# A change to a kernel

A Trainium2 kernel in raw Bass. Each change is traced through the code before it is run; then its result is given, and at the end why.

## The inputs

From the reference program:

~~~python
D_MODEL = 1024
BATCH = 1
SEQ = 256
DEPTH = 1
MIX_WIDTH = D_MODEL
MLA_WIDTH = MIX_WIDTH // 2
RET_WIDTH = MIX_WIDTH - MLA_WIDTH
MLA_HEADS = 4
MLA_NOPE_DIM = 128
MLA_ROPE_DIM = 64
MLA_QK_DIM = MLA_NOPE_DIM + MLA_ROPE_DIM
MLA_V_DIM = MLA_WIDTH // MLA_HEADS
MLA_Q_RANK = 256
MLA_KV_RANK = 128
Q_BLOCK = 128
RET_HEADS = 4
RET_HEAD_DIM = RET_WIDTH // RET_HEADS
RET_CHUNK = 128
MEM_TOKENS = 256
CROSS_HEADS = 4
CROSS_HEAD_DIM = D_MODEL // CROSS_HEADS
N_GROUPS = 4
EXPERTS_PER_GROUP = 8
N_EXPERTS = N_GROUPS * EXPERTS_PER_GROUP
TOP_K = 2
EXPERT_FF = 256
ROPE_BASE = 10000.0
EPS = 1e-6
NEG_INF = -1e30
IN_SPLITS = (MLA_Q_RANK, MLA_KV_RANK, MLA_ROPE_DIM, RET_WIDTH, RET_WIDTH, RET_WIDTH, RET_WIDTH)
IN_COLS = sum(IN_SPLITS)
D_RNN = D_MODEL
RG_HEADS = 4
RG_BLOCK = D_RNN // RG_HEADS
RG_C = 8.0
CONV4_WIDTH = 4
D_CONV = D_MODEL
CONV3_WIDTH = 3
D_FF = ((8 * D_MODEL + 3 * 256 - 1) // (3 * 256)) * 256
PLE_DIM = 256
W_IN = sum(IN_SPLITS_2)
def setup_inputs(seed=0):
    out = dict(first_inputs(seed))
    for name, value in second_inputs(seed + 1).items():
        if name != "x":
            out[name + "_2"] = value
    return out
def setup_inputs(seed=0):
    import zlib
    import numpy as np
    out = dict(_drawn_inputs(seed))
    spreads = {}
    factors = {'mla_q_norm_g': 7.698,
     'mla_kv_norm_g': 8.0,
     'mla_q_qk_g': 8.0,
     'mla_k_qk_g': 8.0,
     'ret_gn_g': 12.741,
     'cross_norm_g': 8.0,
     'mem_norm_g': 4.609,
     'cross_q_qk_g': 4.7,
     'cross_k_qk_g': 5.085,
     'b_rg_r_2': 200.0,
     'b_rg_i_2': 200.0,
     'g_ple_2': 200.0,
     'moe_norm_g': 8.0,
     'router_b_group': 8.0,
     'router_b_expert': 8.0,
     'g_mix_2': 8.0,
     'conv4_b_2': 64.0,
     'w_rg_r_2': 64.0,
     'w_rg_i_2': 38.0,
     'lru_lambda_2': 50.064,
     'g_ffn_2': 47.667,
     'p_2': 8.0,
     'conv4_w_2': 8.0,
     'w_ple_gate_2': 8.0,
     'w_ple_2': 8.0}
    for name, (base, spread) in spreads.items():
        noise = np.random.default_rng([zlib.crc32(name.encode()), seed]).standard_normal(out[name].shape)
        drawn = base * np.exp(spread * noise) if base else spread * noise
        out[name] = __import__('jax').numpy.asarray(drawn.astype(out[name].dtype))
    for name, factor in factors.items():
        out[name] = (out[name] * factor).astype(out[name].dtype)
    return out
~~~

## The kernel

This version passes the check below. Parts that the changes do not touch are left out, as marked.

~~~python
from contextlib import ExitStack
import numpy as np
import concourse.bass as bass
from concourse import mybir
F32 = mybir.dt.float32
F32R = mybir.dt.float32r
I32 = mybir.dt.int32
ALU = mybir.AluOpType
ACT = mybir.ActivationFunctionType
AX = mybir.AxisListType.X
P = 128
D = 1024
T = 2
KD = D // P
# ... lines 15 to 17 left out
HEADS = 4
NOPE, ROPE, QK = 128, 64, 192
CROSS = 256
GROUPS, PER_GROUP = 4, 8
EXPERTS = GROUPS * PER_GROUP
# ... lines 23 to 29 left out
    ident = np.eye(P, dtype=np.float32)
    i = np.arange(P)
    mask = np.zeros((P, 2 * P), np.float32)
# ... lines 33 to 49 left out
def two_pi_parts():
    left, parts = 2 * np.pi, []
    for _ in range(3):
        unit = 2.0 ** (np.floor(np.log2(left)) - 7)
# ... lines 54 to 59 left out
def program(nc, a, out, ctx):
    def sb(name, shape, dt=F32):
        return ctx.enter_context(nc.sbuf_tensor(name, shape, dt))
    sems = {}
    def sem(name):
        if name not in sems:
            sems[name] = ctx.enter_context(nc.semaphore(name))
        return sems[name]
# ... lines 68 to 73 left out
    xT_hi = sb("xT_hi", [P, KD, 2 * P], F32R)
    xT_lo = sb("xT_lo", [P, KD, 2 * P], F32R)
# ... lines 76 to 80 left out
    ident = const[:, 0:P]
    mask = const[:, P:3 * P]
# ... lines 83 to 88 left out
    MEM_G, ATTN_G, CROSS_G, MOE_G, MIX_G, FFN_G, PLE_G = range(7)
    qn_g = sb("qn_g", [P, 2])
    kvn_g = sb("kvn_g", [P, 1])
    nope_g = sb("nope_g", [P, 2])
    rope_g = sb("rope_g", [P, 2, ROPE])
# ... lines 94 to 102 stand in the diff
    vec_in = sb("vec_in", [VEC_ROWS, P])
    vec = sb("vec", [P, VEC_ROWS])
    conv4_w = vec[:, 0:4 * KD]
    conv3_w = vec[:, 4 * KD:7 * KD]
    conv4_b, half_br, half_bi, lam = (vec[:, (7 + n) * KD:(8 + n) * KD] for n in range(4))
    softplus2 = sb("softplus2", [P, KD])
    sums, inverse, rstd, half_rstd = (sb(n, [P, T]) for n in ("sums", "inverse", "rstd", "half_rstd"))
    ffn_scale = sb("ffn_scale", [P, T])
    q_scale = sb("q_scale", [P, T * HEADS])
    head_sums, head_inv, head_rstd = (sb(n, [P, 16]) for n in ("head_sums", "head_inv", "head_rstd"))
# ... lines 113 to 115 left out
    gn_inv, gn_rstd = sb("gn_inv", [P, T * HEADS]), sb("gn_rstd", [P, T * HEADS])
    top, neg_top, exp_sum, exp_inv = (sb(n, [P, 2 * T * HEADS]) for n in ("top", "neg_top", "exp_sum", "exp_inv"))
    logits = sb("logits", [P, T, GROUPS + EXPERTS])
# ... lines 119 to 121 left out
    lam_t = sb("lam_t", [P, 6, KD])
    half = sb("half", [P, 1])
    eps_col, warm = sb("eps_col", [P, 1]), sb("warm", [P, 1])
# ... lines 125 to 130 stand in the diff
    taken = [0]
    def part(words):
        at = taken[0]
# ... lines 134 to 140 left out
    q_mla = share1[:, 0:T * 768].rearrange("p (t h d) -> p t h d", t=T, h=HEADS)
    scores = share1[:, 0:1536]
    q_cross = share1.rearrange("p (t n) -> p t n", t=T)
    share2 = part(2048)
    k_mla = share2[:, 0:1536].rearrange("p (t h d) -> p t h d", t=T, h=HEADS)
# ... lines 146 to 151 left out
    r_gate = r_q.rearrange("p (t n) -> p t n", t=T)
# ... lines 153 to 158 left out
    qT_n, qT_r, kT_n, kT_r = (turned[:, n * 1024:(n + 1) * 1024].rearrange("p (h t) -> p h t", h=HEADS) for n in range(4))
# ... lines 160 to 162 left out
    qk_r = [xs[:, :, 256 * w:256 * w + 256].rearrange("p t (h d) -> p t h d", h=HEADS) for w in (0, 1)]
# ... lines 164 to 169 left out
    y_sq, y_in, y_tanh, c_in, q_inv, decay_a, u_in, states, gr_tanh, gc_tanh, merged = (
        rb(n, [P, 512]) for n in ("y_sq", "y_in", "y_tanh", "c_in", "q_inv", "decay_a", "u_in", "states", "gr_tanh",
                                  "gc_tanh", "merged"))
    rx, conv3, r_tanh, tau, i_tanh, root_tau = (
        rb(n, [P, 2, 256]) for n in ("rx", "conv3", "r_tanh", "tau", "i_tanh", "root_tau"))
# ... lines 175 to 188 left out
    rank = eb("rank", [P, T + 1, GROUPS])
# ... lines 190 to 199 left out
    before = []
# ... lines 201 to 207 left out
    U_RK, U_RV, U_UQ = U_RQ + 2, U_RQ + 4, U_RQ + 6
    before.append((a["mla_w_uq"][0].rearrange("(p k) n -> p (k n)", k=2), 1536))
    before.append((a["mla_w_ukv"][0], 1024))
    U_UKV, U_RG = U_UQ + 1, U_UQ + 2
    before += [columns(w_in, 448 + 512 * 3, 512, h) for h in range(2)]
    U_OUT = len(before)
    U_CQ, U_CO = U_OUT + 4, U_OUT + 8
    for w in ("w_out", "cross_w_q", "cross_w_o"):
        for c in range(2):
# ... lines 217 to 224 stand in the diff
    U_PLE = U_FFN + 3 * STEPS_FFN
    U_END = U_PLE + 5
# ... lines 227 to 241 left out
    class Stream:
        def __init__(self, prefix):
            self.landed = [sem(f"{prefix}weights_landed{s}") for s in range(RING)]
            self.hi_ready, self.lo_ready = sem(prefix + "w_hi_ready"), sem(prefix + "w_lo_ready")
            self.unit_done = sem(prefix + "unit_done")
    main, over = Stream(""), Stream("over_")
    hi_ready, lo_ready, unit_done = main.hi_ready, main.lo_ready, main.unit_done
# ... lines 249 to 253 left out
        dst = stage[:, s, 0:cols]
# ... lines 255 to 257 left out
    def split_hi(act, cols, u0, per=0, i=0, st=main):
        s = u0 % RING
        act.wait_ge(st.landed[s], slot_uses(u0, per, i))
        if u0 >= RING:
            act.wait_ge(st.unit_done, count(u0 - RING + 1, per, i))
        nc.scalar.activation(w_hi[:, s, 0:cols], stage[:, s, 0:cols], ACT.Copy).then_inc(st.hi_ready, 1)
    def split_lo(dve, cols, u0, per=0, i=0, st=main):
        s = u0 % RING
        dve.wait_ge(st.hi_ready, count(u0 + 1, per, i))
        nc.vector.tensor_tensor(w_lo[:, s, 0:cols], stage[:, s, 0:cols], w_hi[:, s, 0:cols].bitcast(F32),
                                ALU.subtract).then_inc(st.lo_ready, 1)
    products = ([f"mem{n}" for n in range(4)] + ["vec"] + [f"kc{n}" for n in range(4)]
                + [f"attn{n}" for n in range(4)]
                + ["cq", "ckv", "rq0", "rq1", "rk0", "rk1", "rs0", "rs1", "rs2", "ro0", "ro1"]
                + [f"{w}{n}" for w in ("qn", "qr", "kn", "kr") for n in (0, 1)]
# ... lines 273 to 279 stand in the diff
    filled = [sem(f"bank{b}_filled") for b in range(4, 8)]
    freed = [sem(f"bank{b}_freed") for b in range(4, 8)]
    def to_fill(pe, name):
        b, g = where[name]
        if g:
            pe.wait_ge(freed[b - 4], g)
        return bank[b]
    def fills(ins, name):
        ins.then_inc(filled[where[name][0] - 4], 1)
    def product(eng, name):
        b, g = where[name]
        eng.wait_ge(filled[b - 4], g + 1)
        return bank[b]
    def frees(ins, name):
        ins.then_inc(freed[where[name][0] - 4], 1)
    def been_read(eng, name):
        b, g = where[name]
        eng.wait_ge(freed[b - 4], g + 1)
# ... lines 298 to 305 left out
    small_loads += [
# ... lines 307 to 313 left out
        (kvn_g[:], a["mla_kv_norm_g"][0].rearrange("(p k) -> p k", k=1)),
# ... lines 315 to 322 stand in the diff
        small_loads.append((rope_g[:, n], a[g][:, NOPE:QK].to_broadcast([P, ROPE])))
    for n, g in enumerate(("cross_q_qk_g", "cross_k_qk_g")):
# ... lines 325 to 329 left out
    (C_K, C_V, C_LAT, C_RQ, C_RK, C_RV, C_UQ, C_UKV, C_RG, C_OUT, C_CQ, C_CO, C_OUT2, C_PLE, C_GATE) = (
        0, 2, 4, 5, 6, 7, 8, 10, 12, 13, 15, 17, 19, 21, 23)
    def pair(c):
        return bank[2 * (c % 2):2 * (c % 2) + 2]
    signalled = [c for c in range(C_GATE + 2) if not (C_OUT <= c < C_CQ or C_CO <= c < C_PLE)]
    def chunk_read(eng, c):
        eng.wait_ge(chunk_freed[c % 2], sum(d % 2 == c % 2 for d in signalled if d <= c))
    def flat3(v):
        return v.rearrange("p k t -> p (k t)")
    NORMS = ("mem", "attn", "crossq", "moe", "mix", "ffn", "ple", "final")
    TURNED = ("mem", "attn", "cat", "crossq", "catc", "moe", "mix", "ffn", "ple")
    def high_ready(eng, name, n):
        eng.wait_ge(sem("xT_hi"), 4 * TURNED.index(name) + n)
# ... lines 343 to 372 left out
    def routing(dve, then):
        tt, ts, stt = nc.vector.tensor_tensor, nc.vector.tensor_scalar, nc.vector.scalar_tensor_tensor
# ... lines 375 to 382 left out
        def first_of_largest(dst, src, best, n, signal=None):
# ... lines 384 to 392 left out
                then(tt(dst, dst, over(best, n), ALU.is_equal))
# ... lines 394 to 400 stand in the diff
        biased, group_hot = scratch(1, GROUPS), scratch(2, GROUPS)
        largest(best, g_logit)
        then(tt(diffs[:, :, 0:GROUPS], g_logit, over(best, GROUPS), ALU.subtract))
# ... lines 404 to 410 left out
        tt(diffs[:, :, GROUPS:], mine, over(best, PER_GROUP), ALU.subtract).then_inc(sem("route_diffs"), 1)
# ... lines 412 to 418 left out
        frees(nc.vector.tensor_copy(rank[:].rearrange("p t g -> p (t g)"), product(dve, "rank")[:, 0:(T + 1) * GROUPS]), "rank")
# ... lines 420 to 492 left out
        for n, unit in enumerate(middle):
# ... lines 494 to 498 left out
        for n, unit in enumerate(last):
# ... lines 500 to 509 left out
        for dst, src in small_loads:
# ... lines 511 to 517 left out
    def _(act):
        for dst, src in first_loads:
            act.dma_start(dst, src).then_inc(sem("first_loaded"), 16)
        chain = [0]
        def then(ins):
            chain[0] += 1
            ins.then_inc(sem("act_chain"), 1)
            act.wait_ge(sem("act_chain"), chain[0])
        split = [0]
        def splits_to(u):
            while split[0] < u:
                split_hi(act, cols_of(split[0]), split[0])
                split[0] += 1
        def root(dst, src, inverse_ready, n=1):
            act.wait_ge(sem(inverse_ready), n)
            return nc.scalar.activation(dst, src, ACT.Sqrt)
# ... lines 534 to 556 left out
                ins.then_inc(sem("xT_hi"), 1)
# ... lines 558 to 568 left out
        def copy_to(dst, name, rows=P, **kw):
            b = product(act, name)
            n = int(np.prod(dst.shape[1:]))
            src = b[0:rows, 0:n]
            if len(dst.shape) == 3:
                src = src.rearrange("p (k n) -> p k n", k=dst.shape[1])
            return nc.scalar.activation(dst, src, ACT.Copy, **kw)
# ... lines 576 to 592 left out
            nc.scalar.activation(r_hi[:], r_w[:], ACT.Copy).then_inc(sem("router_hi"), 1)
# ... lines 594 to 633 left out
        def wide_copy(c, u, dst, name=None):
# ... lines 635 to 653 left out
        act.wait_ge(unit_done, U_UQ + 1)
        for c in range(2):
# ... lines 656 to 658 left out
            ins.then_inc(chunk_freed[(C_UQ + c) % 2], 1)
        splits_to(U_RG + 2)
        act.wait_ge(unit_done, U_UKV + 1)
# ... lines 662 to 667 left out
        chunk_read(act, C_UKV)
        chunk_read(act, C_UKV + 1)
# ... lines 670 to 690 stand in the diff
        for n in range(3):
            frees(copy_to(probsT[:, 512 * n:512 * n + 512], f"pT{n}"), f"pT{n}")
# ... lines 693 to 708 left out
        root(head_rstd[:, 0:8], head_inv[:, 0:8], "qc_inverse").then_inc(sem("qc_rstd"), 1)
# ... lines 710 to 719 left out
        for n in range(4):
            frees(copy_to(c_probsT[:, n // 2, 2 * (n % 2):2 * (n % 2) + 2], f"cp{n}"), f"cp{n}")
        high_parts("catc", None)
        splits_to(U_MOE + 2)
# ... lines 724 to 733 stand in the diff
            def tanhs(e):
                act.wait_ge(unit_done, up_done(base, e))
                for t in range(T):
                    nc.scalar.activation(silu_t[:, t], bank[4 + t][:, 0:FF], ACT.Tanh, scale=scale_of(t)).then_inc(sem(name + "_tanh"), 1)
            def high(e):
                act.wait_ge(sem(name + "_turned"), e + 1)
                nc.scalar.activation(aT_hi[:].rearrange("p k t -> p (k t)"), bank[6][:, :], ACT.Copy).then_inc(sem(name + "_aT_hi"), 1)
# ... lines 741 to 754 left out
        def experts(name, st, base, groups):
            for k in range(KD):
                act.wait_ge(sem(name + "_gathered"), k + 1)
                gain = norm_g[:, MOE_G, k:k + 1]
# ... lines 759 to 779 left out
            def step(g, j):
# ... lines 781 to 790 left out
                if j == 4:
                    act.wait_ge(sem(name + "_banks_free"), (groups + 1) // 2)
                    nc.scalar.activation(token_now[:], token_of[:, bass.ds(g, 1)].rearrange("p g t -> p (g t)").bitcast(F32),
                                         ACT.Copy).then_inc(sem(name + "_token_now"), 1)
# ... lines 795 to 803 left out
        with act.If(overflow(act) > 0):
            act.wait_ge(unit_done, U_HEADS)
# ... lines 806 to 812 left out
        nc.scalar.activation(xs[:, 0], x[:, 0], ACT.Copy, scale=rstd[:, 0:1]).then_inc(sem("mix_scaled"), 1)
        high_parts("mix", MIX_G)
        with act.Fori(0, HEADS) as h:
            def unit(j):
                split_hi(act, 512 if j in (RG_R, RG_I) else SLOT, U_HEADS + j, UNITS_HEAD, h)
            def done(j):
                act.wait_ge(unit_done, h * UNITS_HEAD + (U_HEADS + j + 1))
            def blocks(b):
                return b[:, :].rearrange("p (f t) -> p f t", f=2)
# ... lines 822 to 854 stand in the diff
            done(G_R)
            nc.scalar.activation(gr_tanh[:], bank[5][:, :], ACT.Tanh, scale=0.5).then_inc(sem("gr_tanh"), 1)
            split_hi(act, SLOT, U_HEADS + 10, UNITS_HEAD, h)
            done(G_C)
            nc.scalar.activation(gc_tanh[:], bank[6][:, :], ACT.Tanh, scale=0.5).then_inc(sem("gc_tanh"), 1)
            act.wait_ge(sem("merged"), h + 1)
            nc.scalar.activation(flat3(mT_hi[:])[:, bass.ds(h * 512, 512)], merged[:], ACT.Copy, scale=0.5).then_inc(sem("mT_hi"), 1)
# ... lines 862 to 864 left out
        act.wait_ge(sem("norm_half"), NORMS.index("ffn") + 1)
# ... lines 866 to 868 left out
        copy_to(aT_hi[:], "pT").then_inc(sem("pT_hi"), 1)
        norm(x, [("x_ffn", 4)], "ple", PLE_G)
        act.wait_ge(sem("norm_half"), NORMS.index("ple") + 1)
        act.wait_ge(unit_done, U_PLE + 1)
# ... lines 873 to 876 left out
        for c in range(2):
            splits_to(min(U_END, U_PLE + 2 * c + 5))
            act.wait_ge(unit_done, U_PLE + 2 * c + 3)
            for t in range(T):
                ins = nc.scalar.activation(ple_gate[:, t, 512 * c:512 * c + 512], pair(C_GATE + c)[t][:, :], ACT.Tanh,
                                           scale=half_rstd[:, t:t + 1])
# ... lines 883 to 885 left out
    def _(dve):
        chain = [0]
        def then(ins):
            chain[0] += 1
            ins.then_inc(sem("dve_chain"), 1)
            dve.wait_ge(sem("dve_chain"), chain[0])
        split = [0]
        def splits_to(u):
            while split[0] < u:
                split_lo(dve, cols_of(split[0]), split[0])
                split[0] += 1
        tt, ts, stt = nc.vector.tensor_tensor, nc.vector.tensor_scalar, nc.vector.scalar_tensor_tensor
# ... lines 898 to 922 left out
            ts(half_rstd[:], rstd[:], 0.5, None, ALU.mult).then_inc(sem("norm_half"), 1)
# ... lines 924 to 927 left out
        def rope(src, dst, lo, hi, ta, tb):
            n = hi - lo
            cos, sin = (trig[:, w, :, lo:hi].unsqueeze(2).to_broadcast([P, T, HEADS, n]) for w in (0, 1))
            x1, x2 = src[:, :, :, 0:n], src[:, :, :, n:2 * n]
            tt(dst[:, :, :, 0:n], x1, cos, ALU.mult)
            tt(ta, x2, sin, ALU.mult)
            tt(dst[:, :, :, n:2 * n], x2, cos, ALU.mult)
            then(tt(tb, x1, sin, ALU.mult))
            tt(dst[:, :, :, 0:n], dst[:, :, :, 0:n], ta, ALU.subtract)
            return tt(dst[:, :, :, n:2 * n], dst[:, :, :, n:2 * n], tb, ALU.add)
        def heads4(v, d):
            return v.rearrange("p (t h d) -> p t h d", t=T, d=d)
        tmp_a, tmp_b = silu_t[:].rearrange("p t f -> p (t f)"), silu_g[:].rearrange("p t f -> p (t f)")
# ... lines 941 to 949 left out
        for m in range(8):
            part_ = k_cross[:, m // 4, 256 * (m % 4):256 * (m % 4) + 256]
# ... lines 952 to 960 left out
        for piece in two_pi_parts():
            then(stt(angle[:, 0], angle[:, 3], -piece, angle[:, 0], ALU.mult, ALU.add))
        ts(angle[:, 0], angle[:, 0], PI_BELOW, -PI_BELOW, ALU.min, ALU.max).then_inc(sem("angles"), 1)
# ... lines 964 to 987 stand in the diff
        dve.wait_ge(sem("lat_sums"), 1)
        ts(lat_inv[:, 0:2], lat_sums[:, 0:2], 1.0 / 256, EPS, ALU.mult, ALU.add)
        then(ts(lat_inv[:, 2:4], lat_sums[:, 2:4], 1.0 / 128, EPS, ALU.mult, ALU.add))
        nc.vector.reciprocal(lat_inv[:], lat_inv[:]).then_inc(sem("lat_inverse"), 1)
# ... lines 992 to 1005 left out
        rope(heads4(r_q, 128), heads4(rot_q, 128), 32, 96, heads4(tmp_a, 64), heads4(tmp_b, 64)).then_inc(sem("rot_ready"), 1)
# ... lines 1007 to 1009 left out
        rope(heads4(r_k, 128), heads4(rot_k, 128), 32, 96, heads4(tmp_a, 64), heads4(tmp_b, 64)).then_inc(sem("rot_ready"), 1)
# ... lines 1011 to 1014 left out
        splits_to(U_RG + 2)
        for n in range(2):
            b = product(dve, f"rs{n}")
# ... lines 1018 to 1024 stand in the diff
                ins = nc.vector.bn_stats(gn_stats[:, 4 * t + h], b[:, 128 * h:128 * h + 128])
        then(ins)
        for m in range(T * HEADS):
            ins = nc.vector.bn_aggr(gn_mv[:, m], gn_stats[:, m])
# ... lines 1029 to 1047 stand in the diff
            for h in range(HEADS):
                m = 4 * t + h
# ... lines 1050 to 1056 stand in the diff
        for t in range(T):
            dve.wait_ge(sem("rg_tanh"), t + 1)
            ins = stt(r_gate[:, t], r_gate[:, t], 1.0, pair(C_RG)[t][:, :], ALU.add, ALU.mult)
        ins.then_inc(chunk_freed[C_RG % 2], 1)
# ... lines 1061 to 1078 stand in the diff
            b = product(dve, f"o{t}")
            ins = tt(xs[:, t, 0:512].rearrange("p (h d) -> p h d", h=HEADS), b[:, :].rearrange("p (h d) -> p h d", h=HEADS),
                     exp_inv[:, 4 * t:4 * t + 4].unsqueeze(2).to_broadcast([P, HEADS, P]), ALU.mult)
            frees(ins, f"o{t}")
        low_parts("cat", None)
        def add_chunk(c, chunk, u, signal):
            dve.wait_ge(unit_done, u + 2 * c + 2)
# ... lines 1086 to 1089 left out
        splits_to(U_CQ + 1)
        add_chunk(0, C_OUT, U_OUT, "x_attn")
# ... lines 1092 to 1097 stand in the diff
            b = product(dve, f"qc{n}")
            for j in range(2):
                ins = ts(q_crossT[:, 2 * n + j], b[:, 256 * j:256 * j + 256], cqk_g[:, 0, j:j + 1], None, ALU.mult)
# ... lines 1101 to 1122 left out
        add_chunk(1, C_CO, U_CO, "x_cross")
        norm([("x_cross", 2)], "moe", MOE_G)
# ... lines 1125 to 1130 stand in the diff
                for t in range(T):
                    dve.wait_ge(sem(name + "_tanh"), e * 2 + (t + 1))
                    stt(silu_g[:, t], silu_t[:, t], 1.0, bank[4 + t][:, 0:FF], ALU.add, ALU.mult).then_inc(sem(name + "_silu"), 1)
# ... lines 1134 to 1137 left out
            def low(e):
                dve.wait_ge(sem(name + "_aT_hi"), e + 1)
                tt(flat3(aT_lo[:]), bank[6][:, :], flat3(aT_hi[:]).bitcast(F32), ALU.subtract).then_inc(sem(name + "_aT_lo"), 1)
# ... lines 1141 to 1154 left out
        def add_down(last_unit, signal):
            dve.wait_ge(unit_done, last_unit + 1)
# ... lines 1157 to 1159 left out
        def experts(name, st, base, groups, signal):
            for k in range(KD):
                dve.wait_ge(sem(name + "_xg_hi"), k + 1)
                gain = norm_g[:, MOE_G, k:k + 1]
# ... lines 1164 to 1227 left out
        ts(xs[:, 1], x[:, 1], rstd[:, 1:2], None, ALU.mult).then_inc(sem("mix_scaled"), 1)
# ... lines 1229 to 1235 left out
        with dve.Fori(0, HEADS) as h:
            links = [0]
            def link(ins):
                links[0] += 1
                ins.then_inc(sem("head_chain"), 1)
                dve.wait_ge(sem("head_chain"), h * HEAD_LINKS + links[0])
            def unit(j):
                split_lo(dve, 512 if j in (RG_R, RG_I) else SLOT, U_HEADS + j, UNITS_HEAD, h)
            def done(j):
                dve.wait_ge(unit_done, h * UNITS_HEAD + (U_HEADS + j + 1))
# ... lines 1246 to 1249 left out
            for f in range(2):
                ins = ts(rx[:, f], xpad[:, f, 0:256], col(conv4_w, 0, f), col(conv4_b, 0, f), ALU.mult, ALU.add)
            for tap in range(1, 4):
                link(ins)
# ... lines 1254 to 1276 stand in the diff
               c_in[:].rearrange("p (f t) -> p f t", f=2), ALU.mult).then_inc(sem("cx_read"), 1)
            dve.wait_ge(sem("cx_read"), h + 1)
            for f in range(2):
                ins = ts(conv3[:, f], cpad[:, f, 0:256], col(conv3_w, 0, f), None, ALU.mult)
            for tap in range(1, 3):
                link(ins)
# ... lines 1283 to 1288 stand in the diff
            tt(y_conv, bank[4][:, :], y_conv, ALU.mult).then_inc(sem("b_read"), 1)
            dve.wait_ge(sem("i_tanh"), h * 2 + 2)
# ... lines 1291 to 1305 left out
            stt(merged[:], y_in[:], 0.5, y_conv, ALU.mult, ALU.add).then_inc(sem("merged"), 1)
            dve.wait_ge(sem("mT_hi"), h + 1)
            stt(flat3(mT_lo[:])[:, bass.ds(h * 512, 512)], merged[:], 0.5,
                flat3(mT_hi[:])[:, bass.ds(h * 512, 512)].bitcast(F32), ALU.mult, ALU.subtract).then_inc(sem("mT_lo"), 1)
# ... lines 1310 to 1316 left out
        dve.wait_ge(sem("norm_half"), NORMS.index("ffn") + 1)
# ... lines 1318 to 1339 left out
    def _(pe):
        mm = nc.tensor.matmul
        def three(o, k_hi, k_lo, v_hi, v_lo, start, stop):
            mm(o, k_hi, v_hi, start=start, stop=False)
            mm(o, k_hi, v_lo, start=False, stop=False)
            return mm(o, k_lo, v_hi, start=False, stop=stop)
        def transpose(o, src):
            return nc.tensor.transpose(o, src, ident)
# ... lines 1348 to 1350 left out
        def wide_unit(u, c, h, cols, th, tl, xt=None):
            s = u % RING
            pe.wait_ge(lo_ready, u + 1)
            for k in range(4):
                if xt is not None and k % 2 == 0:
                    been_read(pe, f"{xt}{2 * h + k // 2}")
                for t in range(T):
                    kk, at = 4 * h + k, cols * k
                    ins = three(pair(c)[t][:, 0:cols], th[:, kk, P * t:P * t + P], tl[:, kk, P * t:P * t + P],
                                w_hi[:, s, at:at + cols], w_lo[:, s, at:at + cols], start=kk == 0, stop=kk == KD - 1)
            ins.then_inc(unit_done, 1)
# ... lines 1362 to 1376 left out
        def turn_tiles(name, src_of, n=2):
            for i in range(n):
                b = to_fill(pe, f"{name}{i}")
                for j in range(2):
                    for t in range(T):
                        src = src_of(2 * i + j, t)
                        ins = transpose(b[0:src.shape[1], 256 * j + P * t:256 * j + P * t + P], src)
                fills(ins, f"{name}{i}")
# ... lines 1385 to 1413 left out
        for c in range(2):
            chunk_free(C_UQ + c)
            for k in range(2):
                for t in range(T):
                    at = 768 * k + 384 * c
# ... lines 1419 to 1432 left out
        ins.then_inc(unit_done, 1)
# ... lines 1434 to 1450 left out
        for t in range(T):
            b = to_fill(pe, f"ro{t}")
            for h in range(HEADS):
                o = b[:, P * h:P * h + P]
                ins = mm(o, r_s0[:, h, P * t:P * t + P], r_v[:, 0, P * h:P * h + P], start=True, stop=t == 0)
# ... lines 1456 to 1466 stand in the diff
        def score(o, h, q, keys):
            mm(o, qT_n[:, h, q], kT_n[:, h, keys], start=True, stop=False)
# ... lines 1469 to 1473 left out
        for n in (1, 2):
            b = to_fill(pe, f"s{n}")
# ... lines 1476 to 1483 stand in the diff
            fills(ins, f"pT{n}")
        for n in range(3):
            been_read(pe, f"pT{n}")
        for t in range(T):
            b = to_fill(pe, f"o{t}")
            for h in range(HEADS):
                for k in range(t + 1):
                    at = P * h if t == 0 else 512 + 256 * h + P * k
# ... lines 1492 to 1541 left out
        turn("moe", x, [("x_cross", 2)])
        for n in range(4):
# ... lines 1544 to 1557 stand in the diff
        hot = [route[:, 2, GROUPS * t:GROUPS * t + GROUPS] for t in range(T)]
        mm(b[:, 0:GROUPS], earlier, hot[0], start=True, stop=True)
        mm(b[:, GROUPS:2 * GROUPS], earlier, hot[1], start=True, stop=False)
# ... lines 1561 to 1567 stand in the diff
        def experts(name, st, base, groups):
# ... lines 1569 to 1583 left out
            def columns_of(which, u0, g, first=False):
# ... lines 1585 to 1591 left out
                ins.then_inc(st.unit_done, 1)
            def down(g, j, u0):
# ... lines 1594 to 1596 left out
                for k in range(2):
                    for c in range(2):
                        at = D * k + 512 * c
# ... lines 1600 to 1700 left out
        with pe.Fori(0, HEADS) as h:
            def features(j, b):
                pe.wait_ge(lo_ready, h * UNITS_HEAD + (U_HEADS + j + 1))
                s = (U_HEADS + j) % RING
                for f in range(2):
                    for k in range(KD):
                        at = 256 * k + P * f
                        o = bank[b][:, 256 * f:256 * f + 256]
                        mm(o, w_hi[:, s, at:at + P], xT_hi[:, k, :], start=k == 0, stop=False)
                        mm(o, w_hi[:, s, at:at + P], xT_lo[:, k, :], start=False, stop=False)
                        ins = mm(o, w_lo[:, s, at:at + P], xT_hi[:, k, :], start=False, stop=k == KD - 1)
                ins.then_inc(unit_done, 1)
            def block_diagonal(j, b):
                pe.wait_ge(lo_ready, h * UNITS_HEAD + (U_HEADS + j + 1))
                s = (U_HEADS + j) % RING
                for f in range(2):
                    for k in range(2):
                        at = 256 * k + P * f
                        o = bank[b][:, 256 * f:256 * f + 256]
                        mm(o, w_hi[:, s, at:at + P], rx_hi[:, 256 * k:256 * k + 256], start=k == 0, stop=False)
# ... lines 1721 to 1734 stand in the diff
            for half_ in range(2):
# ... lines 1736 to 1751 left out
        for c in range(2):
            for k in range(2):
                for t in range(T):
                    at = D * k + 512 * c
                    ins = three(pair(C_PLE + c)[t][:, :], aT_hi[:, k, P * t:P * t + P], aT_lo[:, k, P * t:P * t + P],
                                w_hi[:, s, at:at + 512], w_lo[:, s, at:at + 512], start=k == 0, stop=k == 1)
        ins.then_inc(unit_done, 1)
# ... lines 1759 to 1784 left out
~~~

## The check

Each version is built for the chip and then run in the instruction-level simulator with its race detector on. The run must end, and the outputs must be finite and agree with the reference within bounds. A version can fail by a data race, a semaphore race, a deadlock, NaN or inf, wrong values, a read of memory that it has not written, or a refusal by the build. The simulator fills memory that was never written with NaN and refuses most reads of bytes that still belong to an earlier tile.

## Change 1, to the kernel above

~~~diff
--- before.py
+++ after.py
@@ -94,9 +94,10 @@
     cqk_g = sb("cqk_g", [P, 2, 2])
     gn_g = sb("gn_g", [P, 512])
     r_bias = sb("r_bias", [P, GROUPS + EXPERTS])
-    r_w = sb("r_w", [P, KD * (GROUPS + EXPERTS)])
-    r_hi = sb("r_hi", [P, KD * (GROUPS + EXPERTS)], F32R)
-    r_lo = sb("r_lo", [P, KD * (GROUPS + EXPERTS)], F32R)
+    CHOICES = GROUPS + EXPERTS
+    r_w = sb("r_w", [P, KD, CHOICES])
+    r_hi = sb("r_hi", [P, KD, CHOICES], F32R)
+    r_lo = sb("r_lo", [P, KD, CHOICES], F32R)
     pos_i = sb("pos_i", [P, T], I32)
     pos_f = sb("pos_f", [P, T])
     trig = sb("trig", [P, 2, T, 96])
@@ -125,6 +126,7 @@
     hidden = sb("hidden", [P, T, FF])
     silu_t = sb("silu_t", [P, T, FF])
     silu_g = sb("silu_g", [P, T, FF])
+    logitsT = silu_t[0:CHOICES, 0]
     attention_memory = ExitStack()
     arena_words = 16896 + 384
     arena = attention_memory.enter_context(nc.sbuf_tensor("arena", [P, arena_words], F32))
@@ -217,8 +219,8 @@
             before += [columns(a[w][0], 512 * c, 512, h) for h in range(2)]
     U_MOE = len(before)
     U_HEADS = U_MOE + 3 * EXPERTS
-    HEAD_GROUPS = (0, 1, 3, None, 4, None, 2, 5, 6)
-    RX, GELU, C_CONV, RG_R, X_CONV, RG_I, B_CONV, G_R, G_C = range(9)
+    HEAD_GROUPS = (0, 1, 3, 4, None, 2, None, 5, 6)
+    RX, GELU, C_CONV, X_CONV, RG_R, B_CONV, RG_I, G_R, G_C = range(9)
     UNITS_HEAD = len(HEAD_GROUPS)
     U_OUT2 = U_HEADS + UNITS_HEAD * HEADS
     U_FFN = U_OUT2 + 4
@@ -273,7 +275,7 @@
                 + ["s0", "s1", "s2", "pT0", "pT1", "pT2", "o0", "o1"]
                 + [f"cat{n}" for n in range(4)] + [f"crossq{n}" for n in range(4)]
                 + [f"{w}{n}" for w in ("qc", "cs", "cp", "co") for n in range(4)]
-                + [f"catc{n}" for n in range(4)] + [f"moe{n}" for n in range(4)] + ["router", "rank"]
+                + [f"catc{n}" for n in range(4)] + [f"moe{n}" for n in range(4)] + ["router", "logits", "rank"]
                 + [f"mix{n}" for n in range(4)] + [f"ffn{n}" for n in range(4)]
                 + ["pT"] + [f"ple{n}" for n in range(4)])
     where = {name: (4 + n % 4, n // 4) for n, name in enumerate(products)}
@@ -315,8 +317,8 @@
         (gn_g[:], a["ret_gn_g"].to_broadcast([P, 512])),
         (r_bias[:, 0:GROUPS], a["router_b_group"].to_broadcast([P, GROUPS])),
         (r_bias[:, GROUPS:], a["router_b_expert"].to_broadcast([P, EXPERTS])),
-        (r_w[:, 0:KD * GROUPS], a["router_w_group"][0].rearrange("(p k) n -> p (k n)", k=KD)),
-        (r_w[:, KD * GROUPS:], a["router_w_expert"][0].rearrange("(p k) n -> p (k n)", k=KD)),
+        (r_w[:, :, 0:GROUPS], a["router_w_group"][0].rearrange("(p k) n -> p k n", k=KD)),
+        (r_w[:, :, GROUPS:], a["router_w_expert"][0].rearrange("(p k) n -> p k n", k=KD)),
     ]
     for n, g in enumerate(("mla_q_qk_g", "mla_k_qk_g")):
         small_loads.append((nope_g[:, n:n + 1], a[g][0, 0:NOPE].rearrange("(p k) -> p k", k=1)))
@@ -394,7 +396,7 @@
         def pick(dst, src, wide):
             then(tt(wide, src, group_hot.unsqueeze(3).to_broadcast([P, T, GROUPS, PER_GROUP]), ALU.mult))
             then(nc.vector.tensor_reduce(dst, wide.rearrange("p t g e -> p t e g"), AX, ALU.add))
-        been_read(dve, "router")
+        been_read(dve, "logits")
         g_logit = logits[:, :, 0:GROUPS]
         e_logit = logits[:, :, GROUPS:].rearrange("p t (g e) -> p t g e", g=GROUPS)
         best = scratch(0, 1)
@@ -670,21 +672,23 @@
         act.wait_ge(sem("k_pe_placed"), 1)
         head_squares(lambda m: (q_mla if m < 8 else k_mla)[:, m // 4 % 2, m % 4], 16, QK, "qk", turned[:, 2048:])
         root(head_rstd[:], head_inv[:], "qk_inverse").then_inc(sem("qk_rstd"), 1)
-        root(gn_rstd[:], gn_inv[:], "gn_inverse").then_inc(sem("gn_rstd"), 1)
-        act.wait_ge(sem("norm_half"), NORMS.index("attn") + 1)
         splits_to(U_OUT + 2)
-        act.wait_ge(unit_done, U_RG + 2)
-        for t in range(T):
-            nc.scalar.activation(r_gate[:, t], pair(C_RG)[t][:, :], ACT.Tanh, scale=half_rstd[:, t:t + 1]).then_inc(sem("rg_tanh"), 1)
-        for w, dst, dst_r in ((0, qT_n, qT_r), (1, kT_n, kT_r)):
+        def turned_copies(w, dst, dst_r):
             for n in range(2):
                 name = ("qn", "kn")[w] + str(n)
                 frees(copy_to(dst[:, 2 * n:2 * n + 2], name, scale=nope_g[:, w:w + 1]), name)
             for n in range(2):
                 name = ("qr", "kr")[w] + str(n)
                 frees(copy_to(dst_r[0:ROPE, 2 * n:2 * n + 2], name, rows=ROPE), name)
-        act.wait_ge(sem("masked"), 1)
+        turned_copies(0, qT_n, qT_r)
+        root(gn_rstd[:], gn_inv[:], "gn_inverse").then_inc(sem("gn_rstd"), 1)
+        act.wait_ge(sem("norm_half"), NORMS.index("attn") + 1)
+        act.wait_ge(unit_done, U_RG + 2)
+        for t in range(T):
+            nc.scalar.activation(r_gate[:, t], pair(C_RG)[t][:, :], ACT.Tanh, scale=half_rstd[:, t:t + 1]).then_inc(sem("rg_tanh"), 1)
+        turned_copies(1, kT_n, kT_r)
         for m in range(8):
+            act.wait_ge(sem("masked"), 1 if m < 4 else m // 2)
             part_ = scores[:, 128 * m:128 * m + 128] if m < 4 else scores[:, 512 + 256 * (m - 4):768 + 256 * (m - 4)]
             nc.scalar.activation(part_, part_, ACT.Exp, bias=neg_top[:, m:m + 1], scale=q_scale[:, m:m + 1],
                                  accum_out=exp_sum[:, m:m + 1]).then_inc(sem("exped"), 1)
@@ -724,10 +728,11 @@
         norm(x, [("x_cross", 2)], "moe", MOE_G)
         for t in range(T):
             nc.scalar.activation(xs_hi[:, t], x[:, t], ACT.Copy, scale=rstd[:, t:t + 1]).then_inc(sem("xs_hi"), 1)
-        b = product(act, "router")
-        for t in range(T):
-            ins = nc.scalar.activation(logits[:, t], b[:, 64 * t:64 * t + GROUPS + EXPERTS], ACT.Copy, scale=rstd[:, t:t + 1])
-        frees(ins, "router")
+        frees(nc.scalar.activation(logitsT, product(act, "router")[0:CHOICES, 0:T * P], ACT.Copy), "router")
+        b = product(act, "logits")
+        for t in range(T):
+            ins = nc.scalar.activation(logits[:, t], b[:, CHOICES * t:CHOICES * t + CHOICES], ACT.Copy, scale=rstd[:, t:t + 1])
+        frees(ins, "logits")
         act.wait_ge(sem("route_diffs"), 1)
         nc.scalar.activation(exps[:], diffs[:], ACT.Exp).then_inc(sem("route_exps"), 1)
         def swiglu(name, base, steps, scale_of):
@@ -822,33 +827,33 @@
             unit(C_CONV)
             done(RX)
             nc.scalar.activation(xpad[:, :, 3:259], blocks(bank[0]), ACT.Copy).then_inc(sem("rx_copied"), 1)
-            unit(RG_R)
-            done(GELU)
             unit(X_CONV)
             act.wait_ge(sem("conv4_done"), h + 1)
             nc.scalar.activation(rx_hi[:], rx[:].rearrange("p f t -> p (f t)"), ACT.Copy).then_inc(sem("rx_hi"), 1)
+            done(GELU)
             nc.scalar.activation(y_sq[:], bank[1][:, :], ACT.Square)
             nc.scalar.activation(y_in[:], bank[1][:, :], ACT.Copy).then_inc(sem("y_copied"), 1)
+            unit(RG_R)
             act.wait_ge(sem("gelu_inner"), h + 1)
             nc.scalar.activation(y_tanh[:], y_sq[:], ACT.Tanh, scale=float(np.sqrt(2 / np.pi))).then_inc(sem("gelu_tanh"), 1)
             done(C_CONV)
             nc.scalar.activation(c_in[:], bank[2][:, :], ACT.Copy).then_inc(sem("c_copied"), 1)
+            unit(B_CONV)
             unit(RG_I)
             done(RG_R)
             for f in range(2):
                 nc.scalar.activation(r_tanh[:, f], blocks(bank[7])[:, f], ACT.Tanh, scale=0.5,
                                      bias=half_br[:, bass.ds(h * 2 + f, 1)]).then_inc(sem("r_tanh"), 1)
-            unit(B_CONV)
+            unit(G_R)
             act.wait_ge(sem("r_tanh"), h * 2 + 2)
             for f in range(2):
                 nc.scalar.activation(tau[:, f], r_tanh[:, f], ACT.Tanh, scale=softplus2[:, bass.ds(h * 2 + f, 1)],
                                      bias=softplus2[:, bass.ds(h * 2 + f, 1)]).then_inc(sem("tau"), 1)
-            unit(G_R)
+            unit(G_C)
             done(RG_I)
             for f in range(2):
                 nc.scalar.activation(i_tanh[:, f], blocks(bank[0])[:, f], ACT.Tanh, scale=0.5,
                                      bias=half_bi[:, bass.ds(h * 2 + f, 1)]).then_inc(sem("i_tanh"), 1)
-            unit(G_C)
             act.wait_ge(sem("tau"), h * 2 + 2)
             nc.scalar.activation(root_tau[:], tau[:], ACT.Sqrt).then_inc(sem("root_tau"), 1)
             split_hi(act, SLOT, U_HEADS + 9, UNITS_HEAD, h)
@@ -964,24 +969,7 @@
         splits_to(U_LAT)
         dve.wait_ge(sem("angles_abs"), 1)
         ts(angle[:, 2], angle[:, 1], -1.0, float(np.float32(np.pi / 2)), ALU.mult, ALU.add).then_inc(sem("angles_turned"), 1)
-        dve.wait_ge(sem("lambda_exp"), 1)
-        y, z, w, s = (lam_t[:, n] for n in (1, 2, 3, 4))
-        then(ts(z, y, 2.0, None, ALU.add))
-        then(nc.vector.reciprocal(z, z))
-        then(tt(z, z, y, ALU.mult))
-        then(tt(w, z, z, ALU.mult))
-        then(ts(s, w, 1.0 / 19, None, ALU.mult))
         splits_to(U_LAT + 1)
-        for n in range(8, 0, -1):
-            then(stt(s, s, 1.0 / (2 * n + 1), w, ALU.add, ALU.mult))
-        then(stt(s, s, 1.0, z, ALU.add, ALU.mult))
-        then(ts(softplus2[:], lam, -1.0, 0.0, ALU.mult, ALU.max))
-        then(stt(softplus2[:], s, 2.0, softplus2[:], ALU.mult, ALU.add))
-        then(ts(softplus2[:], softplus2[:], 2.0, None, ALU.mult))
-        ts(half_br, half_br, 0.5, None, ALU.mult)
-        then(ts(half_bi, half_bi, 0.5, None, ALU.mult))
-        dve.wait_ge(sem("router_hi"), 1)
-        tt(r_lo[:], r_w[:], r_hi[:].bitcast(F32), ALU.subtract).then_inc(sem("router_lo"), 1)
         splits_to(U_LAT + 2)
         norm([("x_loaded", 16)], "attn", ATTN_G)
         splits_to(U_LAT + 4)
@@ -1018,7 +1006,21 @@
             frees(tt(r_s0[:, 2 * n:2 * n + 2], b[:, :].rearrange("p (h q) -> p h q", h=2), decay[:, 2 * n:2 * n + 2], ALU.mult), f"rs{n}")
         b = product(dve, "rs2")
         frees(tt(r_s1, b[:, :].rearrange("p (h q) -> p h q", h=HEADS), decay[:, :, 0:P], ALU.mult), "rs2")
+        chunk_read(dve, C_UQ)
+        chunk_read(dve, C_UQ + 1)
+        gained = heads4(flat3(hidden[:]), ROPE)
+        for w, v in enumerate((q_mla, k_mla)):
+            gain = rope_g[:, w].unsqueeze(1).unsqueeze(1).to_broadcast([P, T, HEADS, ROPE])
+            then(tt(gained, v[:, :, :, NOPE:QK], gain, ALU.mult))
+            rope(gained, qk_r[w], 0, 32, heads4(tmp_a[:, 0:256], 32), heads4(tmp_b[:, 0:256], 32)).then_inc(sem("qk_turned"), 1)
+            dve.wait_ge(sem("qk_turned"), w + 1)
         inverse_of(head_inv[:], head_sums[:], QK, "qk_sums", 1, "qk_inverse")
+        dve.wait_ge(sem("qk_rstd"), 1)
+        ts(q_scale[:], head_rstd[:, 0:8], QK ** -0.5, None, ALU.mult)
+        k_rstd = head_rstd[:, 8:16].rearrange("p (t h) -> p t h", t=T).unsqueeze(3)
+        tt(k_mla[:, :, :, 0:NOPE], k_mla[:, :, :, 0:NOPE], k_rstd.to_broadcast([P, T, HEADS, NOPE]), ALU.mult)
+        tt(qk_r[1], qk_r[1], k_rstd.to_broadcast([P, T, HEADS, ROPE]), ALU.mult).then_inc(sem("qk_turned"), 1)
+        splits_to(U_OUT + 1)
         for t in range(T):
             b = product(dve, f"ro{t}")
             for h in range(HEADS):
@@ -1029,19 +1031,7 @@
         then(ins)
         then(ts(gn_inv[:], gn_mv[:, :, 1], EPS, None, ALU.add))
         nc.vector.reciprocal(gn_inv[:], gn_inv[:]).then_inc(sem("gn_inverse"), 1)
-        dve.wait_ge(sem("qk_rstd"), 1)
-        ts(q_scale[:], head_rstd[:, 0:8], QK ** -0.5, None, ALU.mult)
-        for m in range(8):
-            part_ = k_mla[:, m // 4, m % 4]
-            ins = ts(part_, part_, head_rstd[:, 8 + m:9 + m], None, ALU.mult)
-        ins.then_inc(sem("qk_scaled"), 1)
-        dve.wait_ge(sem("qk_scaled"), 1)
-        for w, v in enumerate((q_mla, k_mla)):
-            positions = v[:, :, :, NOPE:QK]
-            gain = rope_g[:, w].unsqueeze(1).unsqueeze(1).to_broadcast([P, T, HEADS, ROPE])
-            then(tt(positions, positions, gain, ALU.mult))
-            rope(positions, qk_r[w], 0, 32, heads4(tmp_a[:, 0:256], 32), heads4(tmp_b[:, 0:256], 32)).then_inc(sem("qk_turned"), 1)
-            dve.wait_ge(sem("qk_turned"), w + 1)
+        splits_to(U_OUT + 2)
         dve.wait_ge(sem("gn_rstd"), 1)
         for t in range(T):
             b = bank[where[f"ro{t}"][0]]
@@ -1050,7 +1040,6 @@
                 ins = ts(xs[:, t, 512 + 128 * h:640 + 128 * h], b[:, 128 * h:128 * h + 128], gn_mv[:, m, 0:1],
                          gn_rstd[:, m:m + 1], ALU.subtract, ALU.mult)
             frees(ins, f"ro{t}")
-        splits_to(U_OUT + 2)
         been_read(dve, "ro1")
         for t in range(T):
             stt(xs[:, t, 512:1024], xs[:, t, 512:1024], half_rstd[:, t:t + 1], gn_g[:], ALU.mult, ALU.mult).then_inc(sem("gn_gained"), 1)
@@ -1061,18 +1050,16 @@
         chunk_read(dve, C_RG)
         for t in range(T):
             tt(xs[:, t, 512:1024], xs[:, t, 512:1024], r_gate[:, t], ALU.mult).then_inc(sem("cat_scaled"), 1)
-        b = product(dve, "s0")
-        frees(tt(scores[:, 0:512].rearrange("p (h k) -> p h k", h=HEADS), b[:, :].rearrange("p (h k) -> p h k", h=HEADS),
-                 mask[:, P:].unsqueeze(1).to_broadcast([P, HEADS, P]), ALU.add), "s0")
-        for n in (1, 2):
-            b = product(dve, f"s{n}")
-            frees(tt(scores[:, 512 * n:512 * n + 512].rearrange("p (h k) -> p h k", h=2), b[:, :].rearrange("p (h k) -> p h k", h=2),
-                     mask.unsqueeze(1).to_broadcast([P, 2, 2 * P]), ALU.add), f"s{n}")
         for n in range(3):
+            b, at = product(dve, f"s{n}"), 0 if n == 0 else 2 + 2 * n
+            heads, keys = (HEADS, P) if n == 0 else (2, 2 * P)
+            part_ = scores[:, 512 * n:512 * n + 512].rearrange("p (h k) -> p h k", h=heads)
+            frees(tt(part_, b[:, :].rearrange("p (h k) -> p h k", h=heads),
+                     mask[:, 2 * P - keys:].unsqueeze(1).to_broadcast([P, heads, keys]), ALU.add), f"s{n}")
             been_read(dve, f"s{n}")
-        nc.vector.tensor_reduce(top[:, 0:4], scores[:, 0:512].rearrange("p (h k) -> p h k", h=4), AX, ALU.max)
-        then(nc.vector.tensor_reduce(top[:, 4:8], scores[:, 512:1536].rearrange("p (h k) -> p h k", h=4), AX, ALU.max))
-        stt(neg_top[:, 0:8], top[:, 0:8], -1.0, q_scale[:], ALU.mult, ALU.mult).then_inc(sem("masked"), 1)
+            then(nc.vector.tensor_reduce(top[:, at:at + heads], part_, AX, ALU.max))
+            stt(neg_top[:, at:at + heads], top[:, at:at + heads], -1.0, q_scale[:, at:at + heads], ALU.mult, ALU.mult)\
+                .then_inc(sem("masked"), 1)
         dve.wait_ge(sem("exped"), 8)
         then(nc.vector.reciprocal(exp_inv[:, 0:8], exp_sum[:, 0:8]))
         for t in range(T):
@@ -1092,6 +1079,8 @@
         splits_to(U_CQ + 2)
         add_chunk(1, C_OUT, U_OUT, "x_attn")
         norm([("x_attn", 2)], "crossq", CROSS_G)
+        dve.wait_ge(sem("router_hi"), 1)
+        tt(r_lo[:], r_w[:], r_hi[:].bitcast(F32), ALU.subtract).then_inc(sem("router_lo"), 1)
         splits_to(U_CQ + 6)
         inverse_of(head_inv[:, 0:8], head_sums[:, 0:8], CROSS, "qc_sums", 1, "qc_inverse")
         for n in (1, 3):
@@ -1125,6 +1114,21 @@
         for t in range(T):
             dve.wait_ge(sem("xs_hi"), t + 1)
             stt(xs_lo[:, t], x[:, t], rstd[:, t:t + 1], xs_hi[:, t].bitcast(F32), ALU.mult, ALU.subtract).then_inc(sem("xs_lo"), 1)
+        dve.wait_ge(sem("lambda_exp"), 1)
+        y, z, w, s = (lam_t[:, n] for n in (1, 2, 3, 4))
+        then(ts(z, y, 2.0, None, ALU.add))
+        then(nc.vector.reciprocal(z, z))
+        then(tt(z, z, y, ALU.mult))
+        then(tt(w, z, z, ALU.mult))
+        then(ts(s, w, 1.0 / 19, None, ALU.mult))
+        for n in range(8, 0, -1):
+            then(stt(s, s, 1.0 / (2 * n + 1), w, ALU.add, ALU.mult))
+        then(stt(s, s, 1.0, z, ALU.add, ALU.mult))
+        then(ts(softplus2[:], lam, -1.0, 0.0, ALU.mult, ALU.max))
+        then(stt(softplus2[:], s, 2.0, softplus2[:], ALU.mult, ALU.add))
+        then(ts(softplus2[:], softplus2[:], 2.0, None, ALU.mult))
+        ts(half_br, half_br, 0.5, None, ALU.mult)
+        then(ts(half_bi, half_bi, 0.5, None, ALU.mult))
         routing(dve, then)
         def swiglu(name, base, steps, gate_of):
             def hiddens(e):
@@ -1254,23 +1258,16 @@
                 for f in range(2):
                     ins = stt(rx[:, f], xpad[:, f, tap:tap + 256], col(conv4_w, tap, f), rx[:, f], ALU.mult, ALU.add)
             ins.then_inc(sem("conv4_done"), 1)
-            unit(RG_R)
             unit(X_CONV)
             dve.wait_ge(sem("rx_hi"), h + 1)
             tt(rx_lo[:], rx[:].rearrange("p f t -> p (f t)"), rx_hi[:].bitcast(F32), ALU.subtract).then_inc(sem("rx_lo"), 1)
             dve.wait_ge(sem("y_copied"), h + 1)
             link(ts(y_sq[:], y_sq[:], 0.044715, 1.0, ALU.mult, ALU.add))
             tt(y_sq[:], y_sq[:], y_in[:], ALU.mult).then_inc(sem("gelu_inner"), 1)
+            unit(RG_R)
             dve.wait_ge(sem("gelu_tanh"), h + 1)
             link(stt(y_in[:], y_tanh[:], 1.0, y_in[:], ALU.add, ALU.mult))
-            unit(RG_I)
             unit(B_CONV)
-            dve.wait_ge(sem("tau"), h * 2 + 2)
-            tf = tau[:].rearrange("p f t -> p (f t)")
-            link(ts(q_inv[:], tf, 1.0, None, ALU.add))
-            link(nc.vector.reciprocal(q_inv[:], q_inv[:]))
-            ts(decay_a[:], q_inv[:], 2.0, -1.0, ALU.mult, ALU.add)
-            unit(G_R)
             dve.wait_ge(sem("c_copied"), h + 1)
             done(X_CONV)
             tt(cpad[:, :, 2:258], bank[3][:, :].rearrange("p (f t) -> p f t", f=2),
@@ -1283,6 +1280,13 @@
                 for f in range(2):
                     ins = stt(conv3[:, f], cpad[:, f, tap:tap + 256], col(conv3_w, tap, f), conv3[:, f], ALU.mult, ALU.add)
             link(ins)
+            unit(RG_I)
+            unit(G_R)
+            dve.wait_ge(sem("tau"), h * 2 + 2)
+            tf = tau[:].rearrange("p f t -> p (f t)")
+            link(ts(q_inv[:], tf, 1.0, None, ALU.add))
+            link(nc.vector.reciprocal(q_inv[:], q_inv[:]))
+            ts(decay_a[:], q_inv[:], 2.0, -1.0, ALU.mult, ALU.add)
             unit(G_C)
             done(B_CONV)
             y_conv = conv3[:].rearrange("p f t -> p (f t)")
@@ -1456,11 +1460,13 @@
                 if t:
                     ins = mm(o, r_s1[:, h], r_v[:, 1, P * h:P * h + P], start=False, stop=True)
             fills(ins, f"ro{t}")
-        wide_unit(U_RG + 1, C_RG, 1, 512, xT_hi, xT_lo)
-        for w, v in enumerate((q_mla, k_mla)):
-            pe.wait_ge(sem("qk_turned"), w + 1)
+        def turn_heads(w, v, ready):
+            pe.wait_ge(sem("qk_turned"), ready)
             turn_tiles("qk"[w] + "n", lambda h, t: v[:, t, h, 0:NOPE])
             turn_tiles("qk"[w] + "r", lambda h, t: qk_r[w][:, t, h])
+        turn_heads(0, q_mla, 1)
+        wide_unit(U_RG + 1, C_RG, 1, 512, xT_hi, xT_lo)
+        turn_heads(1, k_mla, 3)
         for name in ("qn", "qr", "kn", "kr"):
             for n in range(2):
                 been_read(pe, f"{name}{n}")
@@ -1476,8 +1482,8 @@
             for j in range(2):
                 ins = score(b[:, 256 * j:256 * j + 256], 2 * (n - 1) + j, slice(P, 2 * P), slice(0, 2 * P))
             fills(ins, f"s{n}")
-        pe.wait_ge(sem("exped"), 8)
         for n in range(3):
+            pe.wait_ge(sem("exped"), 4 + 2 * n)
             b = to_fill(pe, f"pT{n}")
             for j in range(4):
                 ins = transpose(b[:, P * j:P * j + P], scores[:, 512 * n + P * j:512 * n + P * j + P])
@@ -1544,14 +1550,14 @@
             been_read(pe, f"moe{n}")
         pe.wait_ge(sem("router_lo"), 1)
         b = to_fill(pe, "router")
-        for t in range(T):
-            for at, n in ((0, GROUPS), (KD * GROUPS, EXPERTS)):
-                for k in range(KD):
-                    o = b[:, 64 * t + at // KD:64 * t + at // KD + n]
-                    ins = three(o, xT_hi[:, k, P * t:P * t + P], xT_lo[:, k, P * t:P * t + P],
-                                r_hi[:, at + n * k:at + n * k + n], r_lo[:, at + n * k:at + n * k + n],
-                                start=k == 0, stop=k == KD - 1)
+        for k in range(KD):
+            ins = three(b[0:CHOICES, 0:T * P], r_hi[:, k], r_lo[:, k], xT_hi[:, k], xT_lo[:, k], start=k == 0, stop=k == KD - 1)
         fills(ins, "router")
+        been_read(pe, "router")
+        b = to_fill(pe, "logits")
+        for t in range(T):
+            ins = nc.tensor.transpose(b[:, CHOICES * t:CHOICES * t + CHOICES], logitsT[:, P * t:P * t + P], ident[0:CHOICES, 0:CHOICES])
+        fills(ins, "logits")
         pe.wait_ge(sem("group_chosen"), 1)
         pe.wait_ge(sem("ones_set"), 1)
         b = to_fill(pe, "rank")
@@ -1561,7 +1567,7 @@
         mm(b[:, GROUPS:2 * GROUPS], ones[:], hot[0], start=False, stop=True)
         mm(b[:, 2 * GROUPS:3 * GROUPS], ones[:], hot[0], start=True, stop=False)
         fills(mm(b[:, 2 * GROUPS:3 * GROUPS], ones[:], hot[1], start=False, stop=True), "rank")
-        been_read(pe, "router")
+        been_read(pe, "logits")
         been_read(pe, "rank")
         pe.wait_ge(sem("x_cross"), 2)
         pe.wait_ge(sem("xs_lo"), T)
@@ -1721,14 +1727,13 @@
                         mm(o, w_hi[:, s, at:at + P], rx_lo[:, 256 * k:256 * k + 256], start=False, stop=False)
                         ins = mm(o, w_lo[:, s, at:at + P], rx_hi[:, 256 * k:256 * k + 256], start=False, stop=k == 1)
                 ins.then_inc(unit_done, 1)
-            for b, j in enumerate((RX, GELU, C_CONV)):
+            for b, j in enumerate((RX, GELU, C_CONV, X_CONV)):
                 features(j, b)
             pe.wait_ge(sem("rx_lo"), h + 1)
             block_diagonal(RG_R, 7)
-            features(X_CONV, 3)
+            features(B_CONV, 4)
             pe.wait_ge(sem("rx_copied"), h + 1)
             block_diagonal(RG_I, 0)
-            features(B_CONV, 4)
             features(G_R, 5)
             features(G_C, 6)
         for c in range(2):
~~~

### Trace

1. The hunks in order.
- r_w, r_hi and r_lo become [P, KD, 36].
- `logitsT = silu_t[0:CHOICES, 0]` is a [36, 256] view.
- Head units are renumbered: X_CONV=3, RG_R=4, B_CONV=5, RG_I=6.
- Product "logits" is added after "router".
- r_w is loaded as two column ranges.
- Routing waits on "logits" instead of "router".
- ACT: the q copies move ahead of `root(gn_rstd...)` and the rg_tanh block, the k copies stay after them, and exp waits on "masked" in three steps.
- ACT: router goes to logitsT, then logits.
- ACT head loop is reordered.
- DVE: the softplus and r_lo blocks are removed, to reappear later.
- DVE: rope of q and k moves before the norm, and reads the gain product from `gained` (hidden). The k scaling follows qk_rstd and signals qk_turned a third time.
- DVE: the old scaling block is removed (waits qk_rstd, qk_scaled), and the splits move.
- DVE: masking is done per bank.
- DVE: r_lo is placed after crossq, softplus before routing.
- DVE head loop is reordered.
- PE: turn_heads(0) comes before `wide_unit(U_RG + 1...)`, turn_heads(1) after it.
- PE: exped is waited in steps 4, 6, 8.
- PE: the router product is transposed, then turned back.
- PE head loop is reordered.

2. Router shapes. `three(b[0:CHOICES, 0:T * P], r_hi[:, k], ...)` has a stationary operand of 128x36 and a moving one of 128x256. The output is 36 partitions x 256 fp32 = 1024 bytes, inside one bank. k=0 starts and k=7 stops. ACT copies it to logitsT, and PE transposes [36,128] with ident[0:36,0:36] into columns 0:36 and 36:72. Does PE read logitsT before it is written? `been_read(pe, "router")` waits for the ACT copy that frees it, so the read is ordered.

3. Product numbering. mem 0-3, vec 4, kc 5-8, attn 9-12, cq 13, ckv 14, rq 15-16, rk 17-18, rs 19-21, ro0 22, ro1 23, qn0 24, qn1 25, qr0 26, qr1 27, kn 28-29, kr 30-31, s 32-34, pT 35-37, o 38-39. The formula `(4 + n % 4, n // 4)` gives ro0 bank 6 g=5, ro1 bank 7 g=5, qn0 bank 4 g=6, qn1 bank 5 g=6, qr0 bank 6 g=6, qr1 bank 7 g=6. Further on, router is 72 (bank 4), logits 73 (bank 5), rank 74 (bank 6). PE fills them in this order, so the insertion alone keeps the counts consistent.

4. The rope move on DVE. `chunk_read(dve, C_UQ)` and the next wait for the copies of q. ACT's head squares only read q_mla and k_mla, while DVE writes `gained` and qk_r. The k scaling writes k_mla after `dve.wait_ge(sem("qk_rstd"), 1)`, which ACT signals after its squares. The lines that place the k positions are left out. qk_turned goes 1, 2, 3, and PE waits 1 for q and 3 for k. Does the rope need anything from gn? No printed line says so.

5. The moved ACT copies. New ACT order after qk_rstd: `splits_to(U_OUT + 2)`, then `turned_copies(0, qT_n, qT_r)`, then `root(gn_rstd[:], gn_inv[:], "gn_inverse").then_inc(sem("gn_rstd"), 1)`. Does a q copy depend on something that gn_rstd releases? turned_copies(0) takes four products: qn0, qn1, qr0, qr1.

6. First trips, qn0 and qn1. PE `to_fill` for qn0 waits freed of bank 4 at 6. Bank 4 has had products 0, 4, 8, 12, 16, 20, and the last is rs1, freed by DVE in the decay multiply. For qn1 the sixth is rs2 (21), freed likewise. DVE reaches both before the rope, so these two copies can go through.

7. Third trip, qr0. ACT's `product(act, "qr0")` waits filled of bank 6 at 7. PE's turn_tiles("qr") first runs `pe.wait_ge(freed[b - 4], g)` with b=6, g=6. Bank 6 holds products 2, 6, 10, 14, 18, 22, so the sixth free is that of ro0.

8. Who frees ro0? The bn_stats loop on DVE calls `product(dve, f"ro{t}")` and reads the bank, but its printed lines end in `then(ins)` without a free. The free is `frees(ins, f"ro{t}")` after the group normalisation `ts(xs[:, t, 512 + 128 * h:...], b[...], gn_mv..., gn_rstd..., ALU.subtract, ALU.mult)`. Ahead of that loop stands `dve.wait_ge(sem("gn_rstd"), 1)`.

9. Who signals gn_rstd? The printed increment is the root in step 5, on ACT, and the old one at the earlier place was removed. Each queue halts at its waits: ACT waits for qr0 to be filled, PE waits for ro0 to be freed, and DVE waits for gn_rstd, which stands behind ACT's wait. The values stay at filled[2]=6, freed[2]=5, gn_rstd=0. Does another path free bank 6? Each product's free counts once. If an unprinted extra increment existed, the old version's counts would have been off as well, so the printed numbering holds.

10. Was the cycle absent before? There, the root ran before all q copies, so DVE could free ro0 and ro1 and PE could then fill qr0. Only the place of the root relative to the qr copies changed the dependency. Does DVE's split work alter this? `splits_to(U_OUT + 2)` precedes the gn_rstd wait and at most delays it. No timing opens the cycle.

11. Remaining places, briefly. The masking loop: n=0 at=0, n=1 at=4, n=2 at=6. ACT waits 1 for m<4, then 2, 2, 3, 3 for m=4..7. PE waits 4, 6, 8, matching the score columns of each transpose. Each step waits `been_read` before the reduce.

12. Softplus is moved before routing, ahead of its first use in the heads. half_bi is chained, and half_br comes just before it on the same engine. r_lo waits router_hi, and PE waits router_lo later.

13. Head loop. ACT and DVE split units in the order 3, 4, 5, 6, 7, 8 and PE consumes 0..8 in that order. RG_I into bank 0 still waits rx_copied. The number of link calls is unchanged by the moves. RING is left out, so the exact slots cannot be formed.

14. Could anything fail earlier? The rope, its buffers and the qn copies come before the cycle, and the printed lines show them ordered. The build-side shapes of steps 2 and 11 look legal. The cycle of step 9 is met on every schedule: ACT waits on PE for qr0, PE on DVE for ro0, DVE on ACT for gn_rstd. The forecast is a deadlock.

Verdict before the run: it deadlocks (chance of passing: 3 in 100).

### Result

The version deadlocked.

~~~text
DeadlockException: Deadlock detected!
simulate(): machine quiescent with 56 timeline(s) still parked — deadlock:
  core 0 I-125: parked on SemWait { wait: SyncWait { sync_type: semaphore, id: 103, ant_name: Some("w_hi_ready"), wait_mode: sem_ge_imm, wait_value: Some(23), wait_reg: None }, receive_overhead_ns: 0 }
  core 0 I-1934: parked on SemWait { wait: SyncWait { sync_type: semaphore, id: 158, ant_name: Some("gn_rstd"), wait_mode: sem_ge_imm, wait_value: Some(1), wait_reg: None }, receive_overhead_ns: 7 }
  core 0 I-3858: parked on SemWait { wait: SyncWait { sync_type: semaphore, id: 118, ant_name: Some("bank6_freed"), wait_mode: sem_ge_imm, wait_value: Some(6), wait_reg: None }, receive_overhead_ns: 29 }
[cut]
~~~

## Trying a fix

Step 9 found it: I-1934 is DVE waiting for gn_rstd at 1, I-3858 PE waiting for bank6_freed at 6 before qr0. The visible part omits ACT's line. The repair needs the root ahead of turned_copies(0); the q copies still precede the rg_tanh block.

~~~diff
--- before.py
+++ after.py
@@ -681,6 +681,6 @@
                 name = ("qr", "kr")[w] + str(n)
                 frees(copy_to(dst_r[0:ROPE, 2 * n:2 * n + 2], name, rows=ROPE), name)
+        root(gn_rstd[:], gn_inv[:], "gn_inverse").then_inc(sem("gn_rstd"), 1)
         turned_copies(0, qT_n, qT_r)
-        root(gn_rstd[:], gn_inv[:], "gn_inverse").then_inc(sem("gn_rstd"), 1)
         act.wait_ge(sem("norm_half"), NORMS.index("attn") + 1)
         act.wait_ge(unit_done, U_RG + 2)
~~~

DVE parked after splits_to(U_OUT + 2), so ACT's splits and gn_inverse had already happened and the root can run. DVE then frees ro0 and ro1, PE fills qr0 and qr1, and ACT copies them before PE needs their banks again. No count changes. The remaining risk is a later fault that the deadlock hid, in the router turn or the reordered head loop, whose surrounding lines are partly left out; the printed counts there agree. Chance of passing: 82 in 100.

The patched version passed the check.

The pass confirms that the cycle is gone with no count changed; on a chip the patched version was not run. The patch cures the fault, and the same line mends qr1, which needs ro1's free of bank 7. The try says that the repair needs the root ahead of `turned_copies(0)`, which is more than the fault asks for: qn0 and qn1 need only the frees of rs1 and rs2, so a root between the qn copies and the qr copies would also break the cycle. The patch as run gives up the overlap of the qn copies with the wait for `gn_inverse`, a part of the change. The q copies still precede the `norm_half` wait and the rg_tanh block.

## Why change 1 failed

The rule: two products of one bank are ordered by the earlier one's free, so a queue must not wait for the later product before it gives the signal which that free awaits. It comes from the counters in `to_fill`, `product` and `frees`. Before the change, the root's place ahead of all q copies protected these lines.

The Trainium skill's "Debugging Trainium Hangs" names unsatisfiable semaphore waits as a cause of hangs, so a chip would hang too (not run).

The trace in hindsight. The forecast was right, for the real cause. Steps 7 to 9 decided it, and they hold.

The result settles the doubt in step 9 about another free of bank 6: none came. It also shows that DVE got past its weight splits to its `gn_rstd` wait, as step 10 expected. The patched version keeps the router transpose, masking, softplus and head-loop edits of steps 2 and 11 to 13, and its pass supports those closings. Steps 4 and 13 left the k positions and RING open because their lines are left out; neither brought a failure.

To carry over. When a consumer's copies are moved ahead of a signal on one queue, compute for each copied product the bank and the earlier product whose free it needs. Then check that this free does not itself wait for the signal now behind the copies.
